# A change to a kernel

A Trainium2 kernel in raw Bass for eight cores. Each change is traced through the code before it is run; then its result is given, and at the end why.

## The inputs

From the reference program:

~~~python
D_MODEL = 1024
BATCH = 1
SEQ = 1024
DEPTH = 1
ATT_HEAD_DIM = 64
ATT_HEADS_PER_GROUP = 8
ATT_GROUPS = ((128, 1), (512, 4), (2048, 16))
ATT_N_HEADS = ATT_HEADS_PER_GROUP * len(ATT_GROUPS)
ATT_WIDTH = ATT_N_HEADS * ATT_HEAD_DIM
ATT_OUT_WIDTH = ATT_HEADS_PER_GROUP * ATT_HEAD_DIM
ATT_BLOCK = 128
ROPE_THETA = 500000.0
ROPE_DIM = ATT_HEAD_DIM // 4
HGRN_EXPAND = 128
HGRN_HEADS = D_MODEL // HGRN_EXPAND
HGRN_KEY_DIM = HGRN_EXPAND
HGRN_VAL_DIM = D_MODEL // HGRN_HEADS
HGRN_WIDTH = HGRN_HEADS * HGRN_KEY_DIM
HGRN_V_WIDTH = HGRN_HEADS * HGRN_VAL_DIM
HGRN_CHUNK = 64
N_BRANCH = 2
MIX_IN_WIDTH = 3 * ATT_WIDTH + 2 * HGRN_WIDTH + 2 * HGRN_V_WIDTH + N_BRANCH * D_MODEL
D_FF = 2816
PLE_DIM = 256
ALPHA = (2 * DEPTH) ** 0.25
BETA = (8 * DEPTH) ** -0.25
LN_EPS = 1e-5
RMS_EPS = 1e-6
kernel_name = "hybrid_dilated_attn_hgrn2_macaron_deepnorm"
_drawn_inputs = setup_inputs
def setup_inputs(seed: int = 0) -> dict:
    key = jax.random.key(seed)
    ks = jax.random.split(key, 24)
    f32 = jnp.float32
    def nrm(k, shape, scale):
        return jax.random.normal(k, shape, f32) * scale
    def gain(k, shape):
        return 1.0 + 0.05 * jax.random.normal(k, shape, f32)
    def bias(k, shape):
        return 0.02 * jax.random.normal(k, shape, f32)
    x = jax.random.normal(ks[0], (BATCH, SEQ, D_MODEL), f32)
    p = jax.random.normal(ks[1], (DEPTH, BATCH, SEQ, PLE_DIM), f32)
    start = jax.random.randint(ks[2], (BATCH, 1), 0, 4096, dtype=jnp.int32)
    positions = start + jnp.arange(SEQ, dtype=jnp.int32)[None, :]
    return {
        "x": x,
        "p": p,
        "positions": positions,
        "ffn1_w_in": nrm(ks[3], (DEPTH, D_MODEL, 2 * D_FF), D_MODEL ** -0.5),
        "ffn1_w_out": nrm(ks[4], (DEPTH, D_FF, D_MODEL), BETA * D_FF ** -0.5),
        "ln1_g": gain(ks[5], (DEPTH, D_MODEL)),
        "ln1_b": bias(ks[6], (DEPTH, D_MODEL)),
        "w_mix_in": nrm(ks[7], (DEPTH, D_MODEL, MIX_IN_WIDTH), D_MODEL ** -0.5),
        "hgrn_lb_logits": nrm(ks[8], (DEPTH + 1, HGRN_WIDTH), 0.5),
        "hgrn_norm_g": gain(ks[9], (DEPTH, HGRN_V_WIDTH)),
        "w_proj_attn": nrm(ks[10], (DEPTH, ATT_OUT_WIDTH, D_MODEL), ATT_OUT_WIDTH ** -0.5),
        "w_proj_hgrn": nrm(ks[11], (DEPTH, HGRN_V_WIDTH, D_MODEL), HGRN_V_WIDTH ** -0.5),
        "w_mix_out": nrm(ks[12], (DEPTH, D_MODEL, D_MODEL), BETA * D_MODEL ** -0.5),
        "ln2_g": gain(ks[13], (DEPTH, D_MODEL)),
        "ln2_b": bias(ks[14], (DEPTH, D_MODEL)),
        "ffn2_w_in": nrm(ks[15], (DEPTH, D_MODEL, 2 * D_FF), D_MODEL ** -0.5),
        "ffn2_w_out": nrm(ks[16], (DEPTH, D_FF, D_MODEL), BETA * D_FF ** -0.5),
        "ln3_g": gain(ks[17], (DEPTH, D_MODEL)),
        "ln3_b": bias(ks[18], (DEPTH, D_MODEL)),
        "ple_w_proj": nrm(ks[19], (DEPTH, PLE_DIM, D_MODEL), BETA * PLE_DIM ** -0.5),
        "ple_w_gate": nrm(ks[20], (DEPTH, D_MODEL, D_MODEL), D_MODEL ** -0.5),
    }
def setup_inputs(seed=0):
    import zlib
    import numpy as np
    out = dict(_drawn_inputs(seed))
    spreads = {}
    factors = {'hgrn_lb_logits': 6.108, 'hgrn_norm_g': 7.347, 'ln2_b': 2.962, 'ln3_b': 3.028}
    for name, (base, spread) in spreads.items():
        noise = np.random.default_rng([zlib.crc32(name.encode()), seed]).standard_normal(out[name].shape)
        drawn = base * np.exp(spread * noise) if base else spread * noise
        out[name] = __import__('jax').numpy.asarray(drawn.astype(out[name].dtype))
    for name, factor in factors.items():
        out[name] = (out[name] * factor).astype(out[name].dtype)
    return out
~~~

## The kernel

This version passes the check below. Parts that the changes do not touch are left out, as marked.

~~~python
import math
import numpy as np
import concourse.bass as bass
from concourse import mybir
from contextlib import ExitStack
F32 = mybir.dt.float32
F32R = mybir.dt.float32r
I32 = mybir.dt.int32
ACT = mybir.ActivationFunctionType
ALU = mybir.AluOpType
CORES = 8
P = 128
SEQ = 1024
OWN = SEQ // CORES
BEFORE = SEQ - OWN
DM = 1024
HALF = 512
KT = DM // P
# ... lines 19 to 25 left out
GROUPS = 3
PAIRS = 4
DH = 64
ATT_HEADS = 2 * PAIRS
ATT_OUT = ATT_HEADS * DH
ROPE_DIM = 16
ROPE_HALF = ROPE_DIM // 2
# ... lines 33 to 36 left out
PLE_DIM = 256
ROPE_COLS = SEQ + ROPE_HALF
F32_BYTES = 4
RAW_SLOTS = 4
# ... lines 41 to 46 left out
FIRST_UNIT = FILL_BASE - OUT_UNITS
RAW_BEFORE = 2 * FT // RAW_SLOTS
MORE_OUT = 6
RAW_RING = RAW_SLOTS + MORE_OUT
# ... lines 51 to 57 left out
class Weights:
    def __init__(self, nc, ctx, dram):
# ... lines 60 to 66 left out
        self.raw_ready = [ctx.enter_context(nc.semaphore(f"w_raw_ready{s}")) for s in range(RAW_SLOTS)]
        self.hi_ready = ctx.enter_context(nc.semaphore("w_hi_ready"))
        self.ready = ctx.enter_context(nc.semaphore("w_ready"))
        self.used = ctx.enter_context(nc.semaphore("w_used"))
    def raw_place(self, u):
        at = u - FIRST_UNIT
        if u >= ATT_BASE:
            s, use = u % RAW_SLOTS, RAW_BEFORE + STEP_USES + (u - ATT_BASE) // RAW_SLOTS
        elif at % RAW_RING < RAW_SLOTS:
            s, use = (FIRST_UNIT + at % RAW_RING) % RAW_SLOTS, RAW_BEFORE + at // RAW_RING
        else:
            s, use = at % RAW_RING - RAW_SLOTS, at // RAW_RING
# ... lines 79 to 83 left out
        place, arrived, _ = self.raw_place(u)
# ... lines 85 to 91 left out
        place, arrived, _ = self.raw_place(FIRST_UNIT + at)
        sp.dma_start(place, self.dram[unit, :, :]).then_inc(arrived, 16)
    def arrived(self, act, u):
        _, arrived, loads = self.raw_place(u)
# ... lines 96 to 119 left out
LN_TILES = ((0, 4), (4, 6), (6, 8))
LN_BANKS = (1, 3) * KT + (1, 3, 0, 2, 4, 5, 1, 3)
class LayerNorm:
    def __init__(self, nc, ctx, K, name, index, y):
        def sb(n, shape, dt=F32):
            return ctx.enter_context(nc.sbuf_tensor(f"{name}_{n}", shape, dt))
        def sem(n):
            return ctx.enter_context(nc.semaphore(f"{name}_ln_{n}"))
        self.K, self.index = K, index
# ... lines 129 to 133 left out
        self.cols = sb("cols", [P, 2, KT])
        self.step = Step(sem("step"))
# ... lines 136 to 138 left out
        self.low_ready = sem("low_even"), sem("low_odd")
    def loads(self, sp):
        sp.dma_start(self.cols[:, :, :], self.K.ln_cols_dram[self.index, :, :, :]).then_inc(self.loaded, 16)
    def statistics(self, dve, t):
# ... lines 143 to 147 left out
        ins.then_inc(self.step.sem, 1)
    def moments(self, dve, group):
        dve.wait_ge(self.step.sem, self.step.count)
# ... lines 151 to 170 left out
    def row_gpsimd(self, pool, t):
        acc = self.K.acc
        pool.wait_ge(self.scale_ready, self.group(t) + 1)
        pool.tensor_scalar(acc[:, t, :], acc[:, t, :], self.rstd[:, t:t + 1], self.shift[:, t:t + 1],
                           ALU.mult, ALU.add).then_inc(self.xn_ready, 1)
    def turn(self, pe, n):
        K, (first, last), k = self.K, LN_TILES[n // KT], n % KT
        if k == 0:
            pe.wait_ge(self.xn_ready, last)
        if LN_BANKS[n] in LN_BANKS[:n]:
            before = max(x for x in range(n) if LN_BANKS[x] == LN_BANKS[n])
            pe.wait_ge(self.y_ready, before + 1)
        for t in range(first, last):
            ins = pe.transpose(K.ps[LN_BANKS[n]][:, (t - first) * P:(t - first + 1) * P], K.acc[:, t, k * P:(k + 1) * P], K.ident[:, :])
        ins.then_inc(self.turned, 1)
    def part(self, n):
        first, last = LN_TILES[n // KT]
        return (slice(None), n % KT, slice(first * P, last * P))
    def width(self, n):
        first, last = LN_TILES[n // KT]
# ... lines 191 to 194 left out
    def wait_gained(self, eng, n):
        if n == 0:
            eng.wait_ge(self.loaded, 16)
        if n >= 4:
            eng.wait_ge(self.low_ready[n % 2], n // 2 - 1)
# ... lines 200 to 207 left out
    def low(self, eng, n):
# ... lines 209 to 211 left out
        eng.tensor_tensor(self.K.hT_lo[self.part(n)], self.y[:, n % 4, self.width(n)], self.K.hT_hi[self.part(n)].bitcast(F32),
                          ALU.subtract).then_inc(self.low_ready[n % 2], 1)
# ... lines 214 to 217 left out
HG_BLOCKS = 2
# ... lines 219 to 227 left out
STEP_USES = len([at for at in range(len(STEPS)) if at % RAW_RING == 0])
# ... lines 229 to 270 left out
def ffn_block(nc, K, name):
    W, ps, hT_hi, hT_lo, ident = K.W, K.ps, K.hT_hi, K.hT_lo, K.ident
    with ExitStack() as ctx:
        def sb(n, shape, dt=F32):
            return ctx.enter_context(nc.sbuf_tensor(f"{name}_{n}", shape, dt))
        def at(n, shape, place, dt=F32):
            return nc.alloc_sbuf_tensor_at(f"{name}_{n}", shape, dt, offset=place)
        def sem(n):
            return ctx.enter_context(nc.semaphore(f"{name}_{n}"))
# ... lines 280 to 298 left out
        def quarter(rows, cols):
            return hT_hi[:, rows, cols], hT_lo[:, rows, cols]
# ... lines 301 to 345 left out
        sum_made, w_high, w_ready, product_done = sem("sum_made"), sem("w_high"), sem("w_ready"), sem("product_done")
        first_kept, p5_kept, p7_kept, left_silu, right_silu = (sem(n) for n in ("first_kept", "p5_kept", "p7_kept", "left_silu", "right_silu"))
        combined = sem("combined")
        right_step, g_left_made = sem("right_step"), sem("g_left_made")
        right_stored, left_stored = sem("right_stored"), sem("left_stored")
# ... lines 351 to 358 stand in the diff
            return p + 3 if p < EARLY_PAIRS else 3 * p
        def c21_made(p):
            return p + 3 if p < EARLY_PAIRS else 3 * p + 1
        def sums_made(p):
            return 4 * (p - EARLY_PAIRS)
# ... lines 364 to 480 left out
        def _(act):
# ... lines 482 to 598 left out
            for at in range(4, len(STEPS) + EARLY):
# ... lines 600 to 614 left out
                if at in FILL_KEPT:
# ... lines 616 to 619 left out
                    act.activation(rows[:, index * HALF:(index + 1) * HALF], ps[FILL_BANKS[block % 2]][:, :], ACT.Copy).then_inc(fill_free, 1)
        @block.gpsimd
        def _(pool):
            def sums(p):
# ... lines 624 to 628 left out
                pool.tensor_tensor(s1, u[:, left], u[:, right], ALU.add).then_inc(sum_made, 1)
# ... lines 630 to 637 left out
            def right_half(p):
# ... lines 639 to 641 left out
                pool.tensor_tensor(g_right, p5_sum[p % 2], p7_sum, ALU.add).then_inc(right_step, 1)
                pool.wait_ge(right_step, p57_made(p))
                pool.wait_ge(combined, u_made(p))
                pool.tensor_tensor(g_right, g_right, u_sum, ALU.add).then_inc(right_step, 1)
# ... lines 646 to 669 left out
        def _(dve):
# ... lines 671 to 700 left out
            def u_of(p):
# ... lines 702 to 706 left out
                dve.tensor_tensor(u_sum, bank(p, P6), first_sum[p % 2], ALU.add).then_inc(combined, 1)
            def c12(p):
# ... lines 709 to 714 left out
                dve.tensor_tensor(silu_right, bank(p, P3), u_sum, ALU.add).then_inc(combined, 1)
            def c21(p):
                made(dve, p, P4)
                dve.wait_ge(left_stored, 16 * p)
                dve.tensor_tensor(g_left, bank(p, P4), u_sum, ALU.add).then_inc(combined, 1)
# ... lines 720 to 722 left out
            def add_out(q):
                tiles = out_tiles(q, FT - 1)
                for t in tiles:
                    for c in range(2):
# ... lines 727 to 733 left out
                        dve.scalar_tensor_tensor(a, ps[out_bank(q, t, c)][:, :], 0.5, a, ALU.mult, ALU.add).then_inc(out_free, 1)
# ... lines 735 to 806 left out
        def _(pe):
# ... lines 808 to 866 left out
            def fill_step(at, n):
                if n == 0:
                    for low in L.low_ready:
                        pe.wait_ge(low, KT // 2)
                if n % 4 == 0:
                    if n < 8:
                        pe.wait_ge(out_free, 12)
                    else:
                        pe.wait_ge(fill_free, n // 4 - 1)
# ... lines 876 to 887 left out
class RopeTables:
    def __init__(self, nc, ctx, K, positions):
        def sb(n, shape, dt=F32):
            return ctx.enter_context(nc.sbuf_tensor(f"rope_{n}", shape, dt))
        self.K, self.positions, self.angle, self.x = K, positions, K.sin, K.cos
        self.turns = K.gates[:, 0:ROPE_COLS]
        self.cols, self.freq = sb("cols", [P, 2]), sb("freq", [P, ROPE_HALF])
        self.loaded, self.ready = ctx.enter_context(nc.semaphore("rope_loaded")), ctx.enter_context(nc.semaphore("rope_ready"))
        self.setup = Step(ctx.enter_context(nc.semaphore("rope_setup")))
    def loads(self, sp):
        sp.dma_start(self.positions[:, 0:SEQ], self.K.positions_dram.broadcast_to([P, SEQ])).then_inc(self.loaded, 16)
        sp.dma_start(self.positions[:, SEQ:ROPE_COLS], self.K.own_positions_dram).then_inc(self.loaded, 16)
        sp.dma_start(self.cols[:, :], self.K.rope_cols_dram).then_inc(self.loaded, 16)
        sp.dma_start(self.freq[:, :], self.K.rope_freq_dram.broadcast_to([P, ROPE_HALF])).then_inc(self.loaded, 16)
    def vector(self, dve, part):
        angle, turns, x, after = self.angle[:, :], self.turns, self.x[:, :], self.setup.after
# ... lines 904 to 914 left out
        if part == 2:
# ... lines 916 to 919 left out
            dve.tensor_scalar(by_slot, by_slot, self.cols[:, 1:2], None, ALU.mult).then_inc(self.ready, 1)
# ... lines 921 to 935 left out
class Piece:
    def __init__(self, unit, kind, index, first, width, part=None, parts=4):
        self.unit, self.kind, self.index, self.first, self.width, self.part = unit, kind, index, first, width, part
        self.opens = part in (None, 0)
        self.closes = part in (None, parts - 1)
        self.mark = self.bank_use = self.rope = None
def number_pieces(pieces):
    use = rope = 0
    for mark, p in enumerate(pieces):
        p.mark, p.bank_use = mark, use
# ... lines 946 to 952 left out
def spans(width):
    part = width // -(-width // HALF)
    return [(first, part) for first in range(0, width, part)]
def slab_pieces(unit, kind, index, parts=4):
    return [Piece(unit + q, kind, index, 0, OWN, q, parts) for q in range(parts)]
def project(pe, K, p, bank, third=None, tokens=None):
# ... lines 959 to 971 left out
    for x in range(n) if third is None else range(n * third // 3, n * (third + 1) // 3):
        s_hi, s_lo, m_hi, m_lo = terms[x // 3]
        ins = pe.matmul(out, (s_hi, s_hi, s_lo)[x % 3], (m_hi, m_lo, m_hi)[x % 3],
                        start=p.opens and x == 0, stop=p.closes and x == n - 1)
    return ins
KEY_SLOTS = [2 * OWN, 5 * OWN, SEQ]
PAIR_UNITS = [("k", 2), ("v", 2), ("k", 1), ("v", 1), ("k", 0), ("v", 0)]
# ... lines 979 to 981 left out
ATT_BASE = FILL_BASE + FILL_UNITS
ATT_UNITS = PAIRS * len(PAIR_UNITS) + 4 * (len(BETWEEN) + len(AT_END))
RES = 4
RES_Q = OWN // RES
OWN_KEYS = {0: 0, 1: 2 * P, 2: 3 * P}
SCORES_FULL, SCORES_RES = 4 * P, P + 7 * RES_Q
SCORES = SCORES_FULL + SCORES_RES
# ... lines 989 to 997 left out
def residue_slots(r, first, count):
    start = OWN + (RES - 1 - r) + RES * first
    return slice(start, start + RES * (count - 1) + 1, RES)
def v_tile_slots():
    tiles = {V_OWN[g]: (g, slice(0, OWN)) for g in range(GROUPS)}
    tiles[V_BEFORE] = (0, slice(OWN, 2 * OWN))
# ... lines 1004 to 1008 left out
def attention_schedule():
    pieces, order, turns = [], [], []
    unit = 0
    def next_unit():
        nonlocal unit
        order.append(("unit", unit))
        unit += 1
        return ATT_BASE + unit - 1
    def turn(*what):
        order.append(("turn", len(turns)))
        turns.append(what)
    def turn_probs(head):
        turn("probs", head, 0)
        turn("probs", head, 1)
    def add(piece):
        pieces.append(piece)
# ... lines 1025 to 1038 stand in the diff
                    if i and step == 1:
                        turn_probs(first)
                        order.append(("scores", second))
                    if i and step == 2:
                        order.append(("values", first))
                    if i and step == 3:
                        turn_probs(second)
                    if i and step == 4:
                        order.append(("values", second))
                    if step == 6:
                        turn("v", i, 0)
                        turn("v", i, 1)
                    if step == 8:
                        turn("v", i, 2)
            for kind, index in BETWEEN.get(i, []):
                for n in range(4):
                    add(slab_pieces(next_unit() - n, kind, index)[n])
        else:
            for n in range(4 * len(AT_END)):
                add(slab_pieces(next_unit() - n % 4, *AT_END[n // 4])[n % 4])
                if n == 1:
                    turn("v", i - 1, 3)
                    order.append(("scores", first))
                if n == 4:
                    turn_probs(first)
                    order.append(("scores", second))
                if n == 7:
                    order.append(("values", first))
                if n == 8:
                    turn_probs(second)
                if n == 11:
                    order.append(("values", second))
    return number_pieces(pieces), order, turns
def attention_block(nc, K):
    W, ps, ident = K.W, K.ps, K.ident
    MAIN, SCORE_FULL, SCORE_RES, TURN, OUT = (0, 1, 2), 3, 4, (5, 6), 7
    PIECES, ORDER, TURNS = attention_schedule()
# ... lines 1076 to 1078 left out
    turn_at = {what: t for t, what in enumerate(TURNS)}
    evacuated = {}
    for p in PIECES:
        evacuated[p.kind, p.index] = p.bank_use + 1
    with ExitStack() as ctx:
        def sb(n, shape, dt=F32):
            return ctx.enter_context(nc.sbuf_tensor(f"att_{n}", shape, dt))
        def sem(n):
# ... lines 1087 to 1103 stand in the diff
        z_swapped, rope_part, rope_done = sem("z_swapped"), sem("rope_part"), sem("rope_done")
# ... lines 1105 to 1111 stand in the diff
            for n in range(EARLY + RAW_SLOTS, ATT_UNITS + EARLY + RAW_SLOTS):
                W.load(sp, ATT_BASE, n)
        @block.scalar
        def _(act):
            def evacuate(p):
                if not p.closes:
                    return
                act.wait_ge(main_done, p.mark + 1)
                bank = ps[MAIN[p.bank_use % 3]]
# ... lines 1121 to 1132 left out
                act.activation(out, src, ACT.Copy).then_inc(main_free, 1)
# ... lines 1134 to 1138 left out
            for what, x in ORDER:
# ... lines 1140 to 1143 left out
                elif what == "scores":
                    act.wait_ge(negmax_done, x + 1)
                    s = prob[:, x % 2, :]
                    act.activation(s, s, ACT.Exp, bias=neg_max[:, x:x + 1], scale=ATT_SCALE, accum_out=row_sum[:, x:x + 1])\
                       .then_inc(exp_done, 1)
                elif what == "turn" and TURNS[x][0] == "q":
# ... lines 1150 to 1153 left out
                elif what == "turn" and TURNS[x][0] == "probs":
# ... lines 1155 to 1161 left out
                           .then_inc(turn_free[x % 2], 1)
                    else:
                        act.activation(probT[:, head % 2, 4:6, :], bank[:, 0:2 * P].rearrange("p (k q) -> p k q", k=2), ACT.Copy)
                        act.activation(probT[0:PROB_TILES[6], head % 2, 6, :], bank[0:PROB_TILES[6], 2 * P:3 * P], ACT.Copy)\
                           .then_inc(turn_free[x % 2], 1)
# ... lines 1167 to 1172 stand in the diff
                def step(ins):
                    nonlocal steps
                    steps += 1
                    ins.then_inc(q_part, 1)
                for table, out in ((cos, q_cos), (sin, q_sin)):
                    by_token = table[:, SEQ:ROPE_COLS].unsqueeze(1).broadcast_to([P, ATT_HEADS, ROPE_HALF])
                    if g:
                        pool.wait_ge(q_roped, 2 * g)
                    for h in range(2):
                        ins = pool.tensor_tensor(out[:, h, :, :], halves[:, h, :, :], by_token, ALU.mult)
                        step(ins)
                pool.wait_ge(q_part, steps)
                pool.tensor_tensor(halves[:, 0, :, :], q_cos[:, 0, :, :], q_sin[:, 1, :, :], ALU.subtract).then_inc(q_roped, 1)
                pool.tensor_tensor(halves[:, 1, :, :], q_cos[:, 1, :, :], q_sin[:, 0, :, :], ALU.add).then_inc(q_roped, 1)
            for g in range(GROUPS):
                rotate_queries(g)
            for what, p in ORDER:
                if what != "piece" or p.rope is None:
                    continue
# ... lines 1192 to 1200 left out
                pool.tensor_tensor(kT[i % 2][g][:, toks], zp, sp_, ALU.add).then_inc(rope_done, 1)
        @block.vector
        def _(dve):
            def softmax_max(head):
# ... lines 1205 to 1207 left out
                for part, (bank, first, width) in enumerate(((SCORE_FULL, 0, SCORES_FULL), (SCORE_RES, SCORES_FULL, SCORES_RES))):
                    dve.tensor_tensor_reduce(prob[:, head % 2, first:first + width], ps[bank][:, 0:width],
                                             mask[:, first:first + width], 1.0, NEG, ALU.add, ALU.max,
                                             row_max[:, head, part:part + 1]).then_inc(score_free, 1)
                dve.wait_ge(score_free, 2 * head + 2)
                dve.tensor_scalar(neg_max[:, head:head + 1], row_max[:, head, 0:1], row_max[:, head, 1:2], -ATT_SCALE,
# ... lines 1214 to 1220 left out
            for what, x in ORDER:
                if what == "unit":
                    split(x + AHEAD)
                elif what == "piece" and x.rope is not None:
                    n = x.rope
                    dve.wait_ge(main_free, x.bank_use + 1)
# ... lines 1227 to 1231 left out
                elif what == "turn" and TURNS[x][0] == "v":
# ... lines 1233 to 1238 left out
                    for t in range(4):
                        rows = width_of(V_SLOTS[at + t][1])
                        if len(full) == 4:
                            if t:
                                continue
# ... lines 1244 to 1247 left out
                elif what == "values":
                    dve.wait_ge(exp_done, x + 1)
                    dve.reciprocal(inv_sum[:, x:x + 1], row_sum[:, x:x + 1]).then_inc(inv_done, 1)
                    dve.wait_ge(inv_done, x + 1)
                    dve.wait_ge(values_done, x + 1)
                    cols = slice(x * DH, (x + 1) * DH)
                    dve.tensor_scalar(K.att_out[:, cols], ps[OUT][:, cols], inv_sum[:, x:x + 1], None, ALU.mult).then_inc(out_read, 1)
# ... lines 1255 to 1260 stand in the diff
            def scores(head):
                i, rows = head // 2, slice(head % 2 * DH, (head % 2 + 1) * DH)
                q, k = [qT[:, g, i, :] for g in range(GROUPS)], kT[i % 2]
                for g in range(GROUPS):
# ... lines 1265 to 1271 left out
                for g in (1, 2):
                    pe.matmul(full[:, OWN_KEYS[g]:OWN_KEYS[g] + P], q[g][rows, :], k[g][rows, 0:OWN], start=True, stop=True)
# ... lines 1274 to 1279 left out
            def turn(t):
                bank = ps[TURN[t % 2]]
                if t >= 2:
                    pe.wait_ge(turn_free[t % 2], t // 2)
                if TURNS[t][0] == "q":
                    g = TURNS[t][1]
                    pe.wait_ge(q_roped, 2 * g + 2)
                    for i in range(PAIRS):
                        ins = pe.transpose(bank[:, i * P:(i + 1) * P], q_tok[:, g, i * P:(i + 1) * P], ident[:, :])
                elif TURNS[t][0] == "probs":
                    _, head, part = TURNS[t]
                    pe.wait_ge(exp_done, head + 1)
                    for n in range(4 * part, min(4 * part + 4, len(PROB_TILES))):
                        width = PROB_TILES[n]
                        ins = pe.transpose(bank[0:width, n % 4 * P:(n % 4 + 1) * P], prob[:, head % 2, n * P:n * P + width], ident[:, :])
                else:
                    _, i, part = TURNS[t]
                    for n in range(4):
                        g, slots = V_SLOTS[4 * part + n]
                        pe.wait_ge(main_free, evacuated["v", (i, g)])
                        ins = pe.transpose(bank[0:width_of(slots), n * P:(n + 1) * P], vT[g][:, slots], ident[:, :])
                ins.then_inc(turn_done, 1)
            def values(head):
# ... lines 1303 to 1308 left out
                if head:
                    pe.wait_ge(out_read, head)
                cols = slice(head % 2 * DH, (head % 2 + 1) * DH)
                out = ps[OUT][:, head * DH:(head + 1) * DH]
                pT = probT[:, head % 2, :, :]
# ... lines 1314 to 1346 left out
VALUE_BLOCKS, ROUNDS, BLOCK_HEADS, ROUND_TILES = 2, 2, 4, 4
# ... lines 1348 to 1353 left out
def hgrn_schedule():
    pieces, order, turns = [], [], []
    level_at = {FIRST_LEVEL + LEVEL_PIECES * l: l - 1 for l in range(len(LEVELS) + 1)}
    def turn(*what):
        for part in range(2):
            order.append(("turn", len(turns)))
            turns.append((*what, part))
# ... lines 1361 to 1372 left out
    def whole(kind, index, parts, after=None):
# ... lines 1374 to 1382 left out
    def values(block):
        nonlocal unit
        n = ROUNDS * VALUE_PIECES * block
        for part in range(ROUNDS):
            for q in range(4):
                if part == 0:
                    order.append(("unit", unit + q))
                for t in range(ROUND_TILES * part, ROUND_TILES * (part + 1)):
                    p = Piece(HGRN_BASE + unit + q, "i", block, t * OWN, OWN, q)
                    pieces.append(p)
                    order.append(("whole", p))
                    if n in level_at:
                        l = level_at[n]
                        order.append(("diagonal", None) if l < 0 else ("level", l))
                    if n == KEYS_AT:
                        turn("keys", HEADS - 1)
                    if n in OUTS_AT:
                        order.append(("out", OUTS_AT[n]))
# ... lines 1401 to 1404 left out
    def first_states(n):
        order.append(("state", n))
    def last_states(n):
        order.append(("state", BLOCK_HEADS + n))
        if n:
            order.append(("out", BLOCK_HEADS + n - 1))
    def last_out(n):
        if n == 0:
            order.append(("out", HEADS - 1))
    for stage in range(HEADS):
        order.append(("unit", unit))
        for first, width in spans(SEQ):
            p = Piece(HGRN_BASE + unit, "f", stage, first, width)
            pieces.append(p)
            for part in range(3):
                order.append(("third", (p, part)))
# ... lines 1421 to 1427 left out
    for block in range(ATT_BLOCKS):
        whole("att", block, ATT_TILES // 2, None if block else last_out)
    number_pieces(pieces)
    uses = {(p.kind, p.index, p.first): p.bank_use for p in pieces if p.closes}
    for p in pieces:
        p.bank_use = uses[p.kind, p.index, p.first]
    return pieces, order, turns
HGRN_MAIN = (0, 1, 2)
HGRN_BANKS = [HGRN_MAIN[n % 3] for n in range(2 * HEADS)] + [1, 2, 0, 7, 5, 6, 1, 2, 0, 5, 6, 1, 2, 0, 7, 5, 6, 0, 1, 2]
VALUE_USE = [2 * HEADS, 2 * HEADS + 9]
def attention_banks():
    pieces, _, _ = hgrn_schedule()
    return [HGRN_BANKS[p.bank_use] for p in pieces if p.kind == "att" and p.closes]
def hgrn_block(nc, K):
    W, ps, ident = K.W, K.ps, K.ident
    LEVEL, TURN, STATE = (3, 4), (5, 6), 7
    OUT = LEVEL
    PIECES, ORDER, TURNS = hgrn_schedule()
    DONE = last_marks(PIECES)
    turn_at = {what: t for t, what in enumerate(TURNS)}
    with ExitStack() as ctx:
        def sb(n, shape, dt=F32):
            return ctx.enter_context(nc.sbuf_tensor(f"hg_{n}", shape, dt))
        def sem(n):
            return ctx.enter_context(nc.semaphore(f"hg_{n}"))
# ... lines 1453 to 1457 left out
        aT_hi, aT_lo = sb("aT_hi", [P, ATT_TILES, OWN], F32R), sb("aT_lo", [P, ATT_TILES, OWN], F32R)
# ... lines 1459 to 1474 left out
        main_done, main_free = sem("main_done"), sem("main_free")
# ... lines 1476 to 1481 left out
        block = K.block
# ... lines 1483 to 1488 left out
        last_gate = next(p for p in PIECES if (p.kind, p.index, p.closes) == ("gate", GATE_BLOCKS + LATE_GATES - 1, True))
        @block.sync
        def _(sp):
# ... lines 1492 to 1495 left out
            sp.dma_start(K.pT[:, :, :], K.pT_dram).then_inc(K.norm_loaded, 16)
            sp.dma_start(K.cols[:, :, :, :], K.ln_cols_dram.rearrange("i p s k -> p i s k")).then_inc(K.norm_loaded, 16)
# ... lines 1498 to 1525 left out
        def _(act):
# ... lines 1527 to 1529 left out
            def evacuate(p):
# ... lines 1531 to 1535 left out
                if p.kind == "f":
                    if p.index:
                        act.wait_ge(f_made, 2 * (p.index - 1) + half + 1)
                    act.activation(sig[:, half, :], src, ACT.Sigmoid).then_inc(main_free, 1)
                elif p.kind == "i":
# ... lines 1541 to 1548 left out
                    if t == 0:
                        heads = slice(BLOCK_HEADS * p.index, BLOCK_HEADS * (p.index + 1))
                        act.activation(V_own[:, heads, :], src.rearrange("p (h v) -> p h v", h=BLOCK_HEADS), ACT.Copy).then_inc(main_free, 1)
                    else:
                        act.activation(V(p.index, t - 1), src, ACT.Copy, scale=tile_valid[:, t - 1:t]).then_inc(main_free, 1)
                elif p.kind == "gate":
                    act.activation(K.gates[:, p.index * HALF:(p.index + 1) * HALF], src, ACT.Sigmoid).then_inc(main_free, 1)
# ... lines 1556 to 1619 left out
        def _(dve):
            count = 0
            def step(ins):
# ... lines 1623 to 1626 left out
            def forget(p):
                h, half = p.index, p.first // HALF
                dve.wait_ge(main_free, p.bank_use + 1)
                args = one_minus_lb[:, h:h + 1], lb[:, h:h + 1], ALU.mult, ALU.add
                if half == 0:
# ... lines 1632 to 1634 left out
                    dve.tensor_scalar(F[:, 0:HALF - OWN], sig[:, 0, OWN:HALF], *args).then_inc(f_made, 1)
                else:
                    dve.tensor_scalar(F[:, HALF - OWN:BEFORE], sig[:, 1, :], *args).then_inc(f_made, 1)
# ... lines 1638 to 1640 left out
                    dve.tensor_tensor_scan(decay[:, 1:BEFORE + 1], F[:, :], zero[:, 0:1].broadcast_to([P, BEFORE]), 1.0,
                                           ALU.mult, ALU.add).then_inc(scanned, 1)
# ... lines 1643 to 1678 left out
            setup.after(dve, dve.tensor_tensor(lb_tmp[:, :], lb_exp[:, 0, :], lb_exp[:, 1, :], ALU.add))
            setup.after(dve, dve.reciprocal(lb_tmp[:, :], lb_tmp[:, :]))
            setup.after(dve, dve.tensor_tensor(lb[:, :], lb_exp[:, 0, :], lb_tmp[:, :], ALU.mult))
            setup.after(dve, dve.tensor_scalar(one_minus_lb[:, :], lb[:, :], -1.0, 1.0, ALU.mult, ALU.add))
            for what, x in ORDER:
                if what == "split":
                    W.split_lo(dve, HGRN_BASE, x)
                elif what == "third" and x[0].kind == "f" and x[1] == 2:
                    forget(x[0])
                    if x[0].index == HEADS - 1 and x[0].first:
                        step(dve.tensor_scalar(keys[:, :], F_own[:, :], -1.0, 1.0, ALU.mult, ALU.add))
                        dve.wait_ge(hg_made, 1)
                        step(dve.tensor_tensor(block_products[2], pairs(1, 0), pairs(1, 1), ALU.mult))
                elif what == "diagonal":
                    for half in range(2):
                        dve.wait_ge(level_done, half + 1)
                        step(dve.tensor_tensor(att[:, 4 * half:4 * half + 4, :], ps[LEVEL[half]][:, :].rearrange("p (c t) -> p c t", c=4),
                                               ident[:, :].unsqueeze(1).broadcast_to([P, 4, P]), ALU.mult))
                    step(dve.tensor_tensor(Q[:, :], Q[:, :], F_own[:, :], ALU.mult))
# ... lines 1698 to 1700 left out
                elif what == "turn" and TURNS[x][0] == "att":
# ... lines 1702 to 1716 left out
        def _(pe):
            def run(p, part=None):
                bank = HGRN_BANKS[p.bank_use]
                if p.opens and part in (None, 0):
                    before = [n for n in range(p.bank_use) if HGRN_BANKS[n] == bank]
                    if before:
                        pe.wait_ge(main_free, before[-1] + 1)
                    elif bank in TURN:
                        b = TURN.index(bank)
                        pe.wait_ge(turn_free[b], len([t for t in range(len(TURNS)) if t % 2 == b]))
                    if bank == STATE and p.index:
                        pe.wait_ge(state_ready, BLOCK_HEADS)
                if p.kind == "i":
                    ins = values(p, ps[bank])
# ... lines 1731 to 1734 left out
            def values(p, bank):
                s, toks = ring_slot(p.unit), slice(p.first, p.first + OWN)
                m_hi, m_lo = (w[:, s, :].rearrange("p (h x n) -> p x h n", h=BLOCK_HEADS, x=2) for w in (W.hi, W.lo))
                pairs = [(K.hT_hi[:, 2 * p.part + x, toks], K.hT_lo[:, 2 * p.part + x, toks], m_hi[:, x, :, :], m_lo[:, x, :, :]) for x in range(2)]
                return product(pe, bank[:, :].rearrange("p (h n) -> p h n", h=BLOCK_HEADS), pairs, start=p.opens, stop=p.closes)
            def turn(t):
                what, h, part = TURNS[t]
                bank = ps[TURN[t % 2]]
# ... lines 1743 to 1748 stand in the diff
                    src, tiles = q_tok, range(4 * part, 4 * part + 4)
                else:
                    pe.wait_ge(k_made, h + 1)
                    src, tiles = k_dec, range(4 * part, min(4 * part + 4, TILES_BEFORE))
                for n in tiles:
                    ins = pe.transpose(bank[:, n % 4 * P:(n % 4 + 1) * P], src[:, n * P:(n + 1) * P], ident[:, :])
                ins.then_inc(turn_done, 1)
            for what, x in ORDER:
# ... lines 1757 to 1762 left out
                elif what == "turn":
                    turn(x)
# ... lines 1765 to 1781 left out
                elif what == "state":
# ... lines 1783 to 1785 left out
                    block, cols = x // BLOCK_HEADS, slice(x % BLOCK_HEADS * P, (x % BLOCK_HEADS + 1) * P)
                    pe.wait_ge(main_free, VALUE_USE[block] + TT)
                    if x:
                        pe.wait_ge(state_ready, x)
                    for t in range(TILES_BEFORE):
                        ins = pe.matmul(ps[STATE][:, x % 4 * P:(x % 4 + 1) * P], keysT[:, x, t, :], V(block, t)[:, cols],
# ... lines 1792 to 1801 left out
            pe.wait_ge(main_free, VALUE_USE[1] + TT)
# ... lines 1803 to 1818 left out
UNITS = TAIL_BASE + TAIL_UNITS
# ... lines 1820 to 1849 left out
def tail_block(nc, K, out):
# ... lines 1851 to 1857 left out
    with ExitStack() as ctx:
        def sb(n, shape, dt=F32):
            return ctx.enter_context(nc.sbuf_tensor(f"tail_{n}", shape, dt))
        def sem(n):
            return ctx.enter_context(nc.semaphore(f"tail_{n}"))
# ... lines 1863 to 1867 left out
        cols, pT = K.cols, K.pT
# ... lines 1869 to 1887 left out
        block = K.block
# ... lines 1889 to 1948 left out
        def _(act):
# ... lines 1950 to 1979 left out
            act.activation(pT_hi[:, :, :], pT[:, :, :], ACT.Copy).then_inc(pT_high, 1)
# ... lines 1981 to 2021 left out
        def _(pool):
# ... lines 2023 to 2025 left out
            pool.tensor_tensor(pT_lo[:, :, :], pT[:, :, :], pT_hi[:, :, :].bitcast(F32), ALU.subtract).then_inc(pT_ready, 1)
# ... lines 2027 to 2031 left out
        def _(dve):
# ... lines 2033 to 2075 left out
            for h in range(2):
# ... lines 2077 to 2079 left out
                dve.tensor_tensor(m[:, half(h)], m[:, half(h)], weighed[:, half(h)], ALU.add).then_inc(merged, 1)
# ... lines 2081 to 2109 left out
            for h in range(2):
# ... lines 2111 to 2113 left out
                dve.tensor_tensor(m[:, half(h)], gate[:, half(h)], ps[FINAL[h]][:, :], ALU.add).then_inc(final, 1)
        @block.tensor
        def _(pe):
# ... lines 2117 to 2146 left out
            def turn(bank, src, first, tiles, done):
                for n in range(tiles):
                    ins = pe.transpose(ps[bank][:, n * P:(n + 1) * P], src[:, (first + n) * P:(first + n + 1) * P], ident[:, :])
                ins.then_inc(done, 1)
# ... lines 2151 to 2193 left out
            for what, x in mixer_steps():
                if what == "unit" and x < LAST_OUT:
                    mixer_unit(x)
                elif what == "turn":
# ... lines 2198 to 2220 left out
def decoder_layer(nc, drams, out):
    with ExitStack() as ctx:
        K = Core()
        K.ps = [ctx.enter_context(nc.psum_tensor(f"bank{b}", [P, HALF], F32)) for b in range(8)]
        def sb(n, shape, dt=F32):
            return ctx.enter_context(nc.sbuf_tensor(n, shape, dt))
        K.ident = sb("ident", [P, P])
        K.own_place = nc.sbuf_base
        K.own_h, K.att_out, K.hgrn_out, K.gates = sb("own_h", [P, DM]), sb("att_out", [P, ATT_OUT]), sb("hgrn_out", [P, DM]), sb("gates", [P, 2 * DM])
        assert nc.sbuf_base == K.own_place + (4 * DM + ATT_OUT) * F32_BYTES
        K.const_ready = ctx.enter_context(nc.semaphore("const_ready"))
        K.ident_dram, K.xT_dram, K.x_dram, K.pT_dram = drams["ident"], drams["xT"], drams["x"], drams["pT"]
        K.ln_cols_dram = drams["ln_cols"]
        K.positions_dram, K.own_positions_dram = drams["positions"], drams["own_positions"]
        K.rope_cols_dram, K.rope_freq_dram, K.att_mask_dram = drams["rope_cols"], drams["rope_freq"], drams["att_mask"]
        K.level_masks_dram, K.tile_valid_dram = drams["level_masks"], drams["tile_valid"]
        K.lb_logits_dram, K.norm_g_dram = drams["lb_logits"], drams["norm_g"]
        K.norm_g, K.norm_loaded = sb("norm_g", [P, HEADS]), ctx.enter_context(nc.semaphore("norm_loaded"))
        K.tail_hi_ready, K.tail_lo_ready, K.tail_lo_gpsimd = (ctx.enter_context(nc.semaphore(f"tail_{n}")) for n in ("hi_ready", "lo_ready", "lo_gpsimd"))
        K.hgrn_turned = ctx.enter_context(nc.semaphore("hgrn_turned"))
        K.ring_ready = [ctx.enter_context(nc.semaphore(f"ring_ready{s}")) for s in range(RING)]
        K.W = Weights(nc, ctx, drams["units"])
        K.acc_place = nc.sbuf_base
        K.acc = sb("acc", [P, TT, DM])
        K.g_rows = nc.dram_tensor("g_rows", [FT, P, SEQ], F32).ap()
        K.hg = K.hgrn_out
        h_place = nc.sbuf_base
        with nc.sbuf_tensor("hT_hi", [P, KT, SEQ], F32R) as K.hT_hi, nc.sbuf_tensor("hT_lo", [P, KT, SEQ], F32R) as K.hT_lo:
# ... lines 2249 to 2261 stand in the diff
    q, k = np.arange(P)[:, None], np.arange(P)[None, :]
    half = ROPE_DIM // 2
    freq = np.exp(np.float32(-math.log(ROPE_THETA)) * np.arange(half, dtype=np.float32) * np.float32(2.0 / ROPE_DIM))
    rope = np.zeros((P, 2), np.float32)
# ... lines 2266 to 2270 left out
    for m in LEVELS:
        t = np.concatenate([np.arange(b + m, b + 2 * m) for b in range(0, P, 2 * m)])[None, :]
        level.append((q // (2 * m) == t // (2 * m)) & (q % (2 * m) < m))
# ... lines 2274 to 2279 left out
def core_masks(core):
    start = core * OWN
    row = np.arange(P)
    r, q = row // RES_Q, row // RES_Q + RES * (row % RES_Q)
    seen = np.zeros((P, SCORES), bool)
# ... lines 2285 to 2290 left out
    before = (RES - 1 - r)[:, None] + RES * np.arange(SCORES_RES - P)[None, :]
# ... lines 2292 to 2297 left out
def kernel(**inputs):
# ... lines 2299 to 2303 left out
    def columns(w, first, n=P):
# ... lines 2305 to 2308 left out
    units = _np.empty((UNITS, P, DM), _np.float32)
# ... lines 2310 to 2312 left out
        units[at] = unit
# ... lines 2314 to 2318 left out
    for step in [*range(FFN_STEPS), FFN_STEPS - 1]:
# ... lines 2320 to 2327 left out
    first = {"hg": 3 * att + 3 * hgrn, "q": 0, "gate": gates, "hq": 3 * att}
    def put_blocks(blocks):
        for kind, block in blocks:
# ... lines 2331 to 2333 left out
        for kind, group in PAIR_UNITS:
# ... lines 2335 to 2344 left out
    for block in range(ATT_BLOCKS):
# ... lines 2346 to 2350 left out
    for what, *index in tail_schedule():
        if what == "in":
            step, x = index
# ... lines 2354 to 2395 left out
~~~

## The check

Each version is built for the chip and then run in the instruction-level simulator with its race detector on. The run must end, and the outputs must be finite and agree with the reference within bounds. A version can fail by a data race, a semaphore race, a deadlock, NaN or inf, wrong values, a read of memory that it has not written, or a refusal by the build. The simulator fills memory that was never written with NaN and refuses most reads of bytes that still belong to an earlier tile.

## Change 1, to the kernel above

~~~diff
--- before.py
+++ after.py
@@ -351,8 +351,9 @@
         g_in = [sem(f"g_in{s}") for s in range(G_SLOTS)]
         acc_ready, res_ready, out_free, fill_free = (sem(n) for n in ("acc_ready", "res_ready", "out_free", "fill_free"))
         L = LayerNorm(nc, ctx, K, name, 0, y)
+        K.fill_free, K.low_ready = fill_free, L.low_ready
         side = RopeTables(nc, ctx, K, positions)
-        block = ctx.enter_context(nc.Block())
+        block = K.block
         def u_made(p):
             return p + 1 if p < EARLY_PAIRS else 3 * p - 1
         def c12_made(p):
@@ -1025,14 +1026,23 @@
         order.append(("piece", piece))
     for i in range(PAIRS + 1):
         first, second = 2 * i - 2, 2 * i - 1
+        if i == 0:
+            units, halves = [], spans(KEY_SLOTS[2])
+            for step, (x, n) in enumerate(((0, 0), (1, 0), (0, 1), (1, 1))):
+                if n == 0:
+                    units.append(next_unit())
+                kind, g = PAIR_UNITS[x]
+                add(Piece(units[x], kind, (i, g), *halves[n]))
+                if step:
+                    turn("q", step - 1)
         if i < PAIRS:
             for x, (kind, g) in enumerate(PAIR_UNITS):
+                if i == 0 and x < 2:
+                    continue
                 u = next_unit()
                 for n, (at, width) in enumerate(spans(KEY_SLOTS[g])):
                     add(Piece(u, kind, (i, g), at, width))
                     step = 2 * x + n
-                    if i == 0 and 1 <= step <= GROUPS:
-                        turn("q", step - 1)
                     if i and step == 0:
                         turn("v", i - 1, 3)
                         order.append(("scores", first))
@@ -1087,17 +1097,18 @@
             return ctx.enter_context(nc.semaphore(f"att_{n}"))
         cos, sin = K.cos, K.sin
         q_tok = K.gates[:, 0:GROUPS * ATT_OUT].rearrange("p (g c) -> p g c", g=GROUPS)
+        kT1 = [sb(f"kT1_{g}", [P, KEY_SLOTS[g]]) for g in range(GROUPS)]
+        q_cos, q_sin = sb("q_cos", [P, 2, ATT_HEADS, ROPE_HALF]), sb("q_sin", [P, 2, ATT_HEADS, ROPE_HALF])
+        row_max, neg_max = sb("row_max", [P, ATT_HEADS, 2]), sb("neg_max", [P, ATT_HEADS])
+        row_sum, inv_sum = sb("row_sum", [P, ATT_HEADS]), sb("inv_sum", [P, ATT_HEADS])
+        mask = sb("mask", [P, SCORES])
         qT = sb("qT", [P, GROUPS, PAIRS, OWN])
-        q_cos, q_sin = sb("q_cos", [P, 2, ATT_HEADS, ROPE_HALF]), sb("q_sin", [P, 2, ATT_HEADS, ROPE_HALF])
-        kT = [[sb(f"kT{s}_{g}", [P, KEY_SLOTS[g]]) for g in range(GROUPS)] for s in range(2)]
+        kT = [[sb(f"kT0_{g}", [P, KEY_SLOTS[g]]) for g in range(GROUPS)], kT1]
         vT = [K.acc[:, 2, 0:KEY_SLOTS[0]], K.acc[:, 2, KEY_SLOTS[0]:KEY_SLOTS[0] + KEY_SLOTS[1]], K.acc[:, 3, :]]
         V = K.acc[:, 0:2, :].rearrange("p s (t c) -> p (s t) c", c=P)
-        mask = sb("mask", [P, SCORES])
         z, swapped = sb("z", [P, 2, HALF]), sb("swapped", [P, 2, HALF])
         prob = K.acc[:, 4:6, 0:SCORES]
         probT = K.acc[:, 6:8, 0:len(PROB_TILES) * P].rearrange("p s (t q) -> p s t q", q=P)
-        row_max, neg_max = sb("row_max", [P, ATT_HEADS, 2]), sb("neg_max", [P, ATT_HEADS])
-        row_sum, inv_sum = sb("row_sum", [P, ATT_HEADS]), sb("inv_sum", [P, ATT_HEADS])
         mask_ready = sem("mask_ready")
         main_done, main_free = sem("main_done"), sem("main_free")
         q_part, q_roped = sem("q_part"), sem("q_roped")
@@ -1105,7 +1116,8 @@
         score_done, score_free, negmax_done, exp_done = sem("score_done"), sem("score_free"), sem("negmax_done"), sem("exp_done")
         turn_done, turn_free = sem("turn_done"), [sem(f"turn_free{b}") for b in range(2)]
         values_done, inv_done, out_read = sem("values_done"), sem("inv_done"), sem("out_read")
-        block = ctx.enter_context(nc.Block())
+        K.att_out_read = out_read
+        block = K.block
         @block.sync
         def _(sp):
             sp.dma_start(mask[:, :], K.att_mask_dram).then_inc(mask_ready, 16)
@@ -1167,6 +1179,7 @@
         @block.gpsimd
         def _(pool):
             def rotate_queries(g):
+                pool.wait_ge(K.fill_free, HG_BLOCKS + g + 1)
                 heads = q_tok[:, g, :].rearrange("p (h d) -> p h d", d=DH)[:, :, 0:ROPE_DIM]
                 halves = heads.rearrange("p h (two f) -> p two h f", two=2)
                 steps = 4 * g
@@ -1255,6 +1268,9 @@
         @block.tensor
         def _(pe):
             def piece(p):
+                if p.kind == "k" and p.index == (0, 2) and p.first:
+                    for low in K.low_ready:
+                        pe.wait_ge(low, len(LN_TILES) * KT // 2)
                 if p.opens and p.bank_use >= 3:
                     pe.wait_ge(main_free, p.bank_use - 2)
                 project(pe, K, p, ps[MAIN[p.bank_use % 3]]).then_inc(main_done, 1)
@@ -1743,6 +1759,7 @@
                 if t >= 2:
                     pe.wait_ge(turn_free[t % 2], t // 2)
                 if what == "att":
+                    pe.wait_ge(K.att_out_read, ATT_HEADS)
                     src, tiles = K.att_out, range(ATT_TILES)
                 elif what == "q":
                     pe.wait_ge(q_made, part + 1)
@@ -2249,13 +2266,13 @@
             assert nc.sbuf_base == h_place + 2 * KT * SEQ * F32_BYTES
             K.h_place = h_place
             K.arena_place = nc.sbuf_base
+            K.block = ctx.enter_context(nc.Block())
             with nc.sbuf_tensor("cos", [P, ROPE_COLS], F32) as K.cos, nc.sbuf_tensor("sin", [P, ROPE_COLS], F32) as K.sin:
                 ffn_block(nc, K, "ffn1")
                 attention_block(nc, K)
             K.more_raw = [nc.alloc_sbuf_tensor_at(f"more_raw{n}", [P, SLOTS, DM], F32, offset=h_place + (SLOTS + n * KT) * SEQ * F32_BYTES)
                           for n in range(2)]
-            with nc.sbuf_tensor("pT", [P, PLE_DIM // P, OWN], F32) as K.pT, nc.sbuf_tensor("cols", [P, 3, 2, KT], F32) as K.cols, \
-                    nc.Block() as K.block:
+            with nc.sbuf_tensor("pT", [P, PLE_DIM // P, OWN], F32) as K.pT, nc.sbuf_tensor("cols", [P, 3, 2, KT], F32) as K.cols:
                 hgrn_block(nc, K)
                 tail_block(nc, K, out)
 def constants():
~~~

### Trace

Step 1. The diff, hunk by hunk.
- ffn: `fill_free` and `L.low_ready` are published on K, and the block becomes `K.block`.
- schedule: pair 0's four group-2 halves go out as k h0, v h0, k h1, v h1, and q turns 0, 1, 2 follow the last three.
- attention buffers: the same tensors in another allocation order (kT1, q_cos, q_sin, the row statistics and mask first).
- attention: `out_read` is published, and the block becomes `K.block`.
- Pool: `rotate_queries` waits `K.fill_free` for 3, 4, 5.
- PE: k h1 waits both `low_ready` semaphores for `len(LN_TILES) * KT // 2` = 12.
- hgrn PE: the "att" turn waits `att_out_read` 8.
- `nc.Block()` opens once, ahead of ffn.

Two block ends disappear: ffn to attention, and attention to hgrn.

Step 2. Space. The tensors are the same set, and q_cos and q_sin move rather than double. `kT = [[kT0...], kT1]` keeps the index order, so `kT[i % 2]` still picks kT0 for even pairs. Growth is nil.

Step 3. Schedule. At i=0, units 0 and 1 are taken when n == 0. The pieces are (unit 0, k, 0), (unit 1, v, 0), (unit 0, k, 512), (unit 1, v, 512). `if i == 0 and x < 2: continue` skips their second creation. bank_use is 0, 1, 2, 3, so banks 0, 1, 2, 0, and `evacuated["v",(0,2)]` is 4. The fourth waits `main_free` 2 - 1 = 1, which is k h0's evacuation. How a weight slot's last use is recorded for interleaved units stands in omitted lines (946 to 952, 1076 to 1078). The hgrn `values` already interleaves four units over two rounds, so nothing printed shows a failure.

Step 4. Does k h1 read hT_lo in time? `turn` indices run 0..23, so each parity of `low_ready` ends at 12, and the wait asks 12. k h0 and v h0 read tokens 0 to 511, the parts of n = 0..7. `fill_step` at n == 0 waits `KT // 2` = 4 on each parity, which covers n = 0..7. v h1 follows k h1 on PE. Data in hT is covered.

Step 5. Queries. q_tok lies in K.gates. ACT's fill copies write it and increment `fill_free`; two hg blocks then three q blocks would give 3, 4, 5. Pool's waits match those numbers as far as the printed lines go. Both K-published sets outlive their ExitStack; what release does to a semaphore is not printed, and the Trainium skill does not say.

Step 6. PSUM at the ffn to attention boundary. The end of the block used to separate all bank users. `piece` waits only `if p.opens and p.bank_use >= 3`, so k h0 writes bank 0 and v h0 writes bank 1 without a PSUM-free wait. LN_BANKS for n = 16..23 is 1, 3, 0, 2, 4, 5, 1, 3. Turn 22 waits `y_ready` 17 and turn 23 waits 18. If those counts are in turn order, neither covers the reader of n=18 (bank 0) or n=22 (bank 1). The wait for all lows stands at k h1, after v h0. Can v h0 overtake n=22's reader? Fill steps after turn 23 could order it through `fill_free`, since an ACT count after its gains would imply them. Where turns sit among fills is omitted. This stays open.

Step 7. Turn banks. q0 writes bank 5, q1 bank 6, and `t >= 2` means neither waits `turn_free`. q1 waits `q_roped` 4, which follows `fill_free` 4. The fifth fill block (index 4) uses `FILL_BANKS[0]`, and its ACT read increments to 5. If that bank is 6, no wait named here orders q1's transpose after that read; k h1's low wait says nothing of it directly. LN_BANKS takes 0 to 5, which leaves 6 and 7 as the likely pair, but the values are omitted. Again open.

Step 8. The attention to hgrn boundary. What orders hgrn's first MAIN writes? `run` computes `before` from earlier hgrn uses only. For uses 0, 1, 2 (banks 0, 1, 2) it is empty, and `elif bank in TURN` is false. So no printed wait guards the bank against attention's ACT readers, and the diff adds none; its only new hgrn wait is `att_out_read` at the "att" turn.

Step 9. Run attention's end. With U bank uses, the last opening piece waits `main_free` U - 3, so the last three uses, one in each of banks 0, 1, 2, may still be awaiting ACT. The schedule orders items as far as n == 11, so at least three AT_END slabs exist; with three, they close at n = 3, 7, 11. The copy for n=3 precedes ACT's probs copies at n=4, and the n=7 copy precedes those at n=8. PE's values need those transposed probs, so these two are ordered if the omitted head of `values` waits them. The n=11 copy comes after every such ACT item: `order.append(("values", second))` follows the piece, and values(7)'s printed wait is `out_read` 7, given by DVE from head 6. PE then leaves attention without any printed wait on ACT's last `activation(out, src, ACT.Copy)`.

Step 10. Could hgrn's weights order it? Attention's loop splits ahead (`split(x + AHEAD)`), so hgrn's first unit can be ready before the n=11 copy. Stage 0's two f halves share one unit, so banks 0 and 1 follow directly; bank 2 is reached at the next opening. Program order on PE places the matmul after attention's matmuls, but says nothing of ACT's read. The Trainium skill's PSUM page says two engines in the same bank and quadrant at once raise a collision and corrupt the read, so a guard per bank is needed. Which bank holds use U - 1 depends on omitted BETWEEN and AT_END; if it is bank 0, the first hgrn matmul meets it.

Step 11. SBUF at that boundary. pT and cols land over the old cos. SP reaches them after attention's weight loads, which wait for raw slots as ACT proceeds, long after the last rope. cos is probably safe. K.att_out is read by the "att" turn after `out_read` 8, which closes it. At the earlier boundary, mask's DMA carries no printed wait and lands 8864 bytes past cos and sin; the ffn tensor formerly there is omitted.

Step 12. Weighing. Data in hT, the queries and att_out are each closed by an added wait. PSUM banks are not: hgrn's first uses in `run` have no printed wait for attention's last ACT copy, and pieces 0 and 1 and turn q1 lean on omitted ordering. The expected failure is an unordered PSUM access at one of the two lost block ends. A deadlock has no printed cycle, and wrong values would rank behind the detector. Omitted waits could still save it, so the forecast is a moderate one.

Verdict before the run: it fails with a data race (chance of passing: 40 in 100).

### Result

The version failed with a data race.

~~~text
PsumBankConflict: PSUM bank conflict (core 0): PE WRITE(bank1) and the earlier Activation READ(bank1) both use PSUM bank 1, partitions 0-31, and nothing orders them: the earlier instruction is Activation instruction #607 and engine PE is only synchronized with Activation instructions through #606.
Prior Instruction I-7675 : ACT Activation wait:S[att_main_done]>=56 out=[dt.float32@gates_set+1536:[[2048, 128], [1, 512]]] in=[dt.float32@bank1_set:[[512, 128], [1, 512]], 0, 1, 0] func=ActivationFunctionType.Copy  update:S[att_main_free]++1
Current Instruction I-10445 :  PE Matmult out=[dt.float32@bank1_set:[[512, 128], [1, 512]]] in=[dt.float32r@hT_hi_set+512:[[8192, 128], [1, 512]], dt.float32r@w_hi_set:[[4096, 128], [1, 128]]] start_tensor_calc=True stop_tensor_calc=False tile_size=(128, 128) tile_position=(0, 0) 
~~~

## Trying a fix

Steps 8 to 10 found this fault. ACT #607, I-7675, waits `att_main_done` 56 and reads bank 1: attention's last `evacuate`. PE I-10445 writes bank 1 from `hT_hi` + 512, hgrn's use 1, synchronized only through #606. Replacing attention's own block by `K.block` set it off; first uses need attention's per-bank counts.

~~~diff
--- before.py
+++ after.py
@@ -1118,4 +1118,6 @@
         values_done, inv_done, out_read = sem("values_done"), sem("inv_done"), sem("out_read")
         K.att_out_read = out_read
+        K.att_banks = {MAIN[u % 3]: (main_free, u + 1) for u in range(PIECES[-1].bank_use + 1)}
+        K.att_banks[OUT] = (out_read, ATT_HEADS)
         block = K.block
         @block.sync
@@ -1741,4 +1743,7 @@
                         b = TURN.index(bank)
                         pe.wait_ge(turn_free[b], len([t for t in range(len(TURNS)) if t % 2 == b]))
+                    else:
+                        freed, count = K.att_banks[bank]
+                        pe.wait_ge(freed, count)
                     if bank == STATE and p.index:
                         pe.wait_ge(state_ready, BLOCK_HEADS)
~~~

hgrn's first use of banks 0, 1 and 2 now waits for attention's last ACT copy of that bank, and bank 7 for `out_read` 8. The counts come from `PIECES`, and ACT and DVE reach them without anything from hgrn, so no cycle appears. No space is added. The remaining risk is a second race that this one hid, likely between hgrn's buffers and attention's at the same addresses, or in omitted lines of the tail. Chance of passing: 66 in 100.

The patched version passed the check.

The pass confirms that hgrn's first matmul into bank 1 now has the order it lacked, in the simulator; the patched version was not run on a chip. The patch cures the fault. It gives up only the overlap of those openings with attention's last reads, and keeps the shared block. The message names bank 1 only, so the need of the waits for banks 0, 2 and 7 is unproven. "The counts come from `PIECES`" is false for bank 7: its count is `ATT_HEADS`.

## Why change 1 failed

The deciding rule is the Trainium skill's PSUM page: two engines in one bank and quadrant need a semaphore. Before the change the end of attention's own `nc.Block()` supplied that order for every bank, so `run` could search hgrn's own uses alone. A chip is exposed too: by that page an overlap raises `PSUM_COLLISION` and can corrupt the read. Not run there.

The trace in hindsight. Steps 8 to 10 decided it: no wait for uses 0, 1 and 2, and ACT's last copy left unwaited.

Step 3 reaches the right count, 1, but "2 - 1" is not the code's expression: `p.bank_use - 2` at use 3 is 3 - 2 = 1.

Step 10 left the bank open; the message gives bank 1, hence likely hgrn's second use, not its first. The head of `values` was left out in step 9, yet the message's "through #606" agrees with it.

Steps 6 and 7 rested on left-out lines. The patched version leaves those places unchanged and passes, so the detector finds no conflict at the ffn to attention boundary. Step 11's doubt about the mask load is settled the same way for the simulator.

To carry over. When separate blocks are merged into one, check that the first access to every PSUM bank in the later phase is ordered, by its own wait or through other waits, after the other engines' last reads and writes of that bank in the earlier phase; a search over the later phase's own uses does not find them.
